# A change to a kernel

A Trainium2 kernel in raw Bass. Each change is traced through the code before it is run; then its result is given, and at the end why.

## The inputs

From the reference program:

~~~python
D_MODEL = 1024
BATCH = 1
SEQ = 512
DEPTH = 2
DEC_BATCH = 8
DEC_SEQ = 4
PAST_LEN = 2048
PAGE_SIZE = 128
N_EVEN = (DEPTH + 1) // 2
N_ODD = DEPTH // 2
CONV_K = 3
EPS = 1e-6
A_WIDTH = D_MODEL // 2
B_HEADS = 8
B_KV_HEADS = 2
B_GROUP = B_HEADS // B_KV_HEADS
B_HEAD_DIM = (D_MODEL // 2) // B_HEADS
WINDOW = 128
AB_SPLITS = [A_WIDTH, 2 * A_WIDTH, 3 * A_WIDTH, 3 * A_WIDTH + B_HEADS * B_HEAD_DIM,
             3 * A_WIDTH + (B_HEADS + B_KV_HEADS) * B_HEAD_DIM]
D_IN_AB = 3 * A_WIDTH + (B_HEADS + 2 * B_KV_HEADS) * B_HEAD_DIM
D_MIX_AB = A_WIDTH + B_HEADS * B_HEAD_DIM
C_HEADS = 8
C_DK = 128
C_DV = D_MODEL // C_HEADS
C_DK_T = C_HEADS * C_DK
C_DV_T = C_HEADS * C_DV
D_IN_C = 2 * C_DK_T + 2 * C_DV_T
HGRN_CHUNK = 64
D_FF = ((8 * D_MODEL // 3 + 255) // 256) * 256
kernel_name = 'hybrid_shortconv_swa_hgrn2_convffn_step'
_drawn_inputs = setup_inputs
def setup_inputs(seed: int = 0) -> dict:
    key = jax.random.key(seed)
    ks = jax.random.split(key, 24)
    f32 = jnp.float32
    def nrm(k, shape, scale=1.0):
        return scale * jax.random.normal(k, shape, f32)
    win_buf = min(WINDOW, PAST_LEN)
    return {
        'x_prompt': nrm(ks[0], (BATCH, SEQ, D_MODEL)),
        'x_sample': nrm(ks[1], (DEC_BATCH, DEC_SEQ, D_MODEL)),
        'state_conv_a': nrm(ks[2], (N_EVEN, DEC_BATCH, CONV_K - 1, A_WIDTH)),
        'cache_swa_k': nrm(ks[3], (N_EVEN, DEC_BATCH, win_buf, B_KV_HEADS, B_HEAD_DIM)),
        'cache_swa_v': nrm(ks[4], (N_EVEN, DEC_BATCH, win_buf, B_KV_HEADS, B_HEAD_DIM)),
        'state_hgrn': nrm(ks[5], (N_ODD, DEC_BATCH, C_HEADS, C_DK, C_DV), 0.3),
        'state_ffn_conv': nrm(ks[6], (DEPTH, DEC_BATCH, CONV_K - 1, D_FF), 0.5),
        'norm_mix_pre': 1.0 + nrm(ks[7], (DEPTH, D_MODEL), 0.02),
        'norm_mix_post': 1.0 + nrm(ks[8], (DEPTH, D_MODEL), 0.02),
        'norm_ffn_pre': 1.0 + nrm(ks[9], (DEPTH, D_MODEL), 0.02),
        'norm_ffn_post': 1.0 + nrm(ks[10], (DEPTH, D_MODEL), 0.02),
        'w_in_ab': nrm(ks[11], (N_EVEN, D_MODEL, D_IN_AB), D_MODEL ** -0.5),
        'conv_a_w': nrm(ks[12], (N_EVEN, CONV_K, A_WIDTH), CONV_K ** -0.5),
        'attn_sinks': nrm(ks[13], (N_EVEN, B_HEADS)),
        'w_out_ab': nrm(ks[14], (N_EVEN, D_MIX_AB, D_MODEL), D_MIX_AB ** -0.5),
        'w_in_c': nrm(ks[15], (N_ODD, D_MODEL, D_IN_C), D_MODEL ** -0.5),
        'hgrn_lb_logits': nrm(ks[16], (DEPTH, C_DK_T)),
        'hgrn_norm_g': 1.0 + nrm(ks[17], (N_ODD, C_DV), 0.02),
        'w_out_c': nrm(ks[18], (N_ODD, C_DV_T, D_MODEL), C_DV_T ** -0.5),
        'w_ffn_up': nrm(ks[19], (DEPTH, D_MODEL, 2 * D_FF), D_MODEL ** -0.5),
        'ffn_conv_w': nrm(ks[20], (DEPTH, CONV_K, D_FF), CONV_K ** -0.5),
        'w_ffn_down': nrm(ks[21], (DEPTH, D_FF, D_MODEL), D_FF ** -0.5),
    }
def setup_inputs(seed=0):
    import zlib
    import numpy as np
    out = dict(_drawn_inputs(seed))
    spreads = {}
    factors = {'norm_ffn_post': 2.914, 'hgrn_norm_g': 5.283}
    for name, (base, spread) in spreads.items():
        noise = np.random.default_rng([zlib.crc32(name.encode()), seed]).standard_normal(out[name].shape)
        drawn = base * np.exp(spread * noise) if base else spread * noise
        out[name] = __import__('jax').numpy.asarray(drawn.astype(out[name].dtype))
    for name, factor in factors.items():
        out[name] = (out[name] * factor).astype(out[name].dtype)
    return out
~~~

## The kernel

This version passes the check below. Parts that the changes do not touch are left out, as marked.

~~~python
from contextlib import ExitStack
import numpy as np
import concourse.bass as bass
from concourse import mybir
F32 = mybir.dt.float32
F32R = mybir.dt.float32r
I32 = mybir.dt.int32
ALU = mybir.AluOpType
ACT = mybir.ActivationFunctionType
AX_X = mybir.AxisListType.X
P = 128
D = 1024
TP, NB, TS = 512, 8, 4
T = TP + NB * TS
H = T // 2
KD = D // P
A_W = 512
CA = A_W // P
WIN = 128
NBLK = TP // WIN
HD = 64
GRP = 4
# ... lines 23 to 31 left out
NEG = -1e30
PHASES = [("in_ab", 18, 8), ("out_ab", 8, 8), ("up0", 2 * KF, 8), ("down0", 2 * KD, KFH),
          ("in_c", 4 * HEADS, 8), ("out_c", 8, 8), ("up1", 2 * KF, 8), ("down1", 2 * KD, KFH)]
UNIT0, TILE0, _n, _t = {}, {}, 0, 0
for _name, _units, _kt in PHASES:
    UNIT0[_name], TILE0[_name] = _n, _t
# ... lines 38 to 48 left out
MIX_PRE, MIX_POST, FFN_PRE, FFN_POST = range(4)
def gain_col(kind, layer):
    return V_GAIN + (kind * 2 + layer) * KD
# ... lines 52 to 54 left out
    first = (kt + 1) // 2
    return n, h, (0, first)[h], (first, kt - first)[h]
HALF = (KFH + 1) // 2 * P
class Steps:
    def __init__(self, sem):
        self.sem, self.n = sem, 0
    def mark(self, ins):
        ins.then_inc(self.sem, 1)
        self.n = self.n + 1
    def wait(self, eng):
        eng.wait_ge(self.sem, self.n)
# ... lines 66 to 70 left out
    bias = np.where(ok[:, None], -slopes[None, :, None] * dist[:, None], NEG).astype(np.float32)
# ... lines 72 to 90 left out
def build(nc, dram):
    ctx = ExitStack()
    def sb(name, shape, dt=F32, at=ctx):
        return at.enter_context(nc.sbuf_tensor(name, shape, dt))
    def bank(name):
        return ctx.enter_context(nc.psum_tensor(name, [P, 512], F32))
    def sem(name):
        return ctx.enter_context(nc.semaphore(name))
    with ctx:
        x = sb("x", [P, KD, T])
        rstd = sb("rstd", [P, T])
        S = [sb(f"scratch{i}", [P, T]) for i in range(4)]
        vec = sb("vec", [P, NV])
        lb = sb("lb", [P, 8, HEADS])
        eps = sb("eps", [P, 1])
        arrival = sb("arrival", [P, 6])
        ones = sb("ones", [P, P])
# ... lines 108 to 119 left out
        with ExitStack() as at:
            mix = sb("mix", [P, KD, T], F32, at)
            over = sb("mix_rest", [P, KD, T], F32, at)
            with ExitStack() as a:
                y_hi = sb("y_hi", [P, KD, T], F32R, a)
                y_lo = sb("y_lo", [P, KD, T], F32R, a)
                with ExitStack() as b:
# ... lines 127 to 134 left out
                    bias = sb("bias", [P, 8, 2 * WIN], F32, b)
# ... lines 136 to 143 left out
                with ExitStack() as b:
# ... lines 145 to 148 left out
                    AT = sb("AT", [P, TP], F32, b)
# ... lines 150 to 165 left out
        acc = [ctx.enter_context(nc.psum_tensor(f"acc{i}", [P, 2, 512], F32)) for i in range(2)]
        A = [bank(f"aux{i}") for i in range(4)]
        raw_ready = [sem(f"raw_ready{i}") for i in range(4)]
        hi_ready = sem("hi_ready")
        lo_ready = sem("lo_ready")
        half_done = sem("half_done")
        evac = sem("evac")
        x_in = [sem(f"x_in{k}") for k in range(KD)]
        const_in = sem("const_in")
        const_a = sem("const_a")
        const_c = sem("const_c")
# ... lines 177 to 182 stand in the diff
        h_ready = sem("h_ready")
# ... lines 184 to 190 stand in the diff
        tap_ready = sem("tap_ready")
        conv_done = sem("conv_done")
        act_done = sem("act_done")
        gate_ready = sem("gate_ready")
        g_hi_ready = sem("g_hi_ready")
        g_ready = sem("g_ready")
        act_step, dve_step, pool_step = sem("act_step"), sem("dve_step"), sem("pool_step")
        qbd_ready, kc_ready = sem("qbd_ready"), sem("kc_ready")
        vT_done, vT_copied = sem("vT_done"), sem("vT_copied")
        s_done, s_biased, p_exp, p_sum, p_ready = [sem(n) for n in
                                                   ("s_done", "s_biased", "p_exp", "p_sum", "p_ready")]
        pT_done, pT_copied, o_done, yb_hi, yb_lo = [sem(n) for n in
# ... lines 203 to 210 left out
        def tile(name, i):
            return TILE0[name] + i + 1
        def tok2(ap):
            return ap.rearrange("p (a b) -> p a b", a=2)
        def sample(ap, n=TS):
            return ap.rearrange("p (b t) -> p b t", b=NB)
        acc_v = [a[:, :, 0:H] for a in acc]
        block = ctx.enter_context(nc.Block())
        @block.sync
        def _(sp_q):
# ... lines 221 to 227 left out
            def unit(name, u, i):
                n, kt_ = UNIT0[name] + u, half_of(2 * UNIT0[name])[3] + half_of(2 * UNIT0[name] + 1)[3]
                if not isinstance(i, int) or n + 4 * i >= 4:
                    sp_q.wait_ge(lo_ready, 2 * (n + 4 * i) - 6)
                src = dram["w_" + name]
                sp_q.dma_start(raw[n % 4][:, 0:kt_ * P], src[u + 4 * i, :, :]
                               ).then_inc(raw_ready[n % 4], 16)
            for name, units, kt_ in PHASES:
                if name == "in_ab":
                    for u in range(units):
                        unit(name, u, 0)
                        if u == 3:
                            sp_q.dma_start(kc[:, :, 0:WIN], dram["kcT"]).then_inc(const_a, 16)
                            sp_q.dma_start(vc[:], dram["vc"].rearrange("b k f -> k b f")).then_inc(const_a, 16)
                            sp_q.dma_start(bias[:], dram["c_bias"]).then_inc(const_a, 16)
                            sp_q.dma_start(bias_s[:], dram["c_bias_s"]).then_inc(const_a, 16)
                    continue
# ... lines 245 to 250 stand in the diff
                n, half_, _, kts = half_of(m + off if isinstance(off, int) else m)
                slot = n % 2
                pe.wait_ge(lo_ready, m + 1 + off)
                for k in range(kts):
                    cols = slice(half_ * HALF + k * P, half_ * HALF + (k + 1) * P)
                    kk_ = kt_base + k
                    if tile_waits is not None:
                        pe.wait_ge(*tile_waits(kk_))
                    passes = [(w_hi, moving[0]), (w_hi, moving[1]), (w_lo, moving[0])]
                    for q, (w, mv) in enumerate(passes):
                        for t in range(2):
                            mm = pe.matmul(acc[out][:, t, 0:H], w[slot][:, cols], mv[:, kk_, t * H:(t + 1) * H],
# ... lines 263 to 272 stand in the diff
            def values_transposed(part):
                if part == 0:
                    pe.wait_ge(evac, tile("in_ab", 5))
                    for n in range(NBLK):
                        mm = pe.transpose(A[2][:, n * P:(n + 1) * P], v_sb[:, n * P:(n + 1) * P], ident[:])
                else:
# ... lines 279 to 281 left out
                    for b in range(4):
                        c = TP + (b0 + b) * TS
                        mm = pe.transpose(A[4 - part][0:TS, b * P:(b + 1) * P], v_sb[:, c:c + TS], ident[:])
                mm.then_inc(vT_done, 1)
            def sample_scores():
# ... lines 287 to 289 left out
                for b in range(NB):
                    r = 32 * (b % 4)
                    mm = pe.matmul(A[b // 4][r:r + 32, 0:WIN + TS], qbd[:, b, :], kc[:, b, :], start=True, stop=True)
                mm.then_inc(s_done, 1)
            def sample_probs_transposed():
                pe.wait_ge(p_ready, 1)
                pe.wait_ge(vT_copied, 3)
                for c in range(2):
                    pe.transpose(A[2][:, c * P:(c + 1) * P], pr_s[:, c, 0:WIN], ident[:])
                    mm = pe.transpose(A[3][0:TS, c * P:(c + 1) * P], pr_s[:, c, WIN:WIN + TS], ident[:])
                mm.then_inc(pT_done, 1)
            def sample_out():
                pe.wait_ge(pT_copied, 2)
                for b in range(NB):
                    r = 32 * (b % 4)
                    pe.matmul(A[2][:, 32 * b:32 * b + 32], vc[:, b, :], pT_s[:, b // 4, r:r + 32], start=True, stop=False)
                    mm = pe.matmul(A[2][:, 32 * b:32 * b + 32], vnew[:, b, :], pT_n[:, b // 4, r:r + 32],
                                   start=False, stop=True)
                mm.then_inc(o_done, 1)
            def scores(s):
# ... lines 310 to 313 left out
                for j in range(GRP):
                    mm = pe.matmul(A[j // 2][:, (j % 2) * 256 + lo_k:(j % 2) * 256 + 256],
# ... lines 316 to 318 left out
            def probs_transposed(s):
# ... lines 320 to 323 left out
                for c in range(1 if s < 2 else 0, 2):
                    for j in range(GRP):
                        mm = pe.transpose(A[2 + c][:, j * P:(j + 1) * P], pr[s % 2][:, j, c * WIN:(c + 1) * WIN], ident[:])
                mm.then_inc(pT_done, 1)
            def attention_out(s):
                n, g = divmod(s, 2)
                pe.wait_ge(pT_copied, 2 * s + 4)
                first = 1 if n == 0 else 0
                for c in range(first, 2):
                    mm = pe.matmul(A[2][64 * g:64 * g + 64, :], vtok[:, n - 1 + c, 64 * g:64 * g + 64], pT[:, c, :],
                                   start=c == first, stop=c == 1)
                mm.then_inc(o_done, 1)
# ... lines 336 to 343 left out
            pe.wait_ge(const_in, 64)
            for u in range(18):
                if u >= 2:
                    pe.wait_ge(evac, u - 1)
# ... lines 348 to 354 stand in the diff
            def out_phase(name, moving, norm, ready):
                for i in range(2):
# ... lines 357 to 362 stand in the diff
                stats(norm)
            def yb_ready(k):
                return (g_ready, k + 1) if k < CA else (yb_lo, 9)
            out_phase("out_ab", (y_hi, y_lo), 1, yb_ready)
            def ffn(layer):
                name = f"up{layer}"
                norm = 2 + 4 * layer
                def up(i, peeled_first):
                    for u in range(4):
                        pe.wait_ge(evac, TILE0[name] + u - 1 + 4 * i)
# ... lines 373 to 379 stand in the diff
                    up(i, False)
                name = f"down{layer}"
# ... lines 382 to 387 stand in the diff
                            for e in range(2):
                                half(2 * (UNIT0[name] + 2 * tile + r) + e, 8 * i, tile, (g_hi, g_lo),
                                     KFH * r + 6 * e, r == 0 and e == 0, r == 1 and e == 1)
                down(0, True)
                with pe.Fori(1, KD // 2) as i:
                    down(i, False)
                stats(norm + 1)
            ffn(0)
            def levels(hd, which):
                b = (1, 2, 3, 0, 1)[which]
                lhs, rhs = (E2, E1) if which == 0 else (lev[which - 1], lev[which - 1])
                for c in range(NCH):
                    cs = slice(c * CH, (c + 1) * CH)
                    mm = pe.matmul(A[b][:, cs], lhs[:, cs], rhs[:, cs], start=True, stop=True)
                mm.then_inc(C["al_done"], 1)
            def hgrn_tick(t, prev, cur):
                if prev is not None:
# ... lines 405 to 423 left out
                    if t == 3:
# ... lines 425 to 427 left out
                        for c in range(NCH):
                            cs = slice(c * CH, (c + 1) * CH)
                            mm = pe.matmul(A[3][:, cs], vt[:, c, :], AT[:, cs], start=True, stop=c == 0)
                            if c:
                                mm = pe.matmul(A[3][:, cs], Sst[:, c - 1, :], qG[:, cs], start=False, stop=True)
                        pe.matmul(A[2][:, 0:NB * TS], vt_s[:], AT_s[:], start=True, stop=False,
                                  skip_group_check=True)
                        for b in range(NB):
                            mm = pe.matmul(A[2][:, b * TS:(b + 1) * TS], S0[:, b, :], qG[:, TP + b * TS:TP + (b + 1) * TS],
# ... lines 437 to 443 left out
                if cur is not None:
# ... lines 445 to 457 left out
                    if t == 7:
# ... lines 459 to 461 left out
                        for c in range(NCH):
                            mm = pe.matmul(A[2][:, c * P:(c + 1) * P], kt[:, c, :], vt[:, c, :], start=True, stop=True)
                        mm.then_inc(C["u_done"], 1)
                        pe.wait_ge(C["vbd_ready"], cur + 1)
                        pe.matmul(A[3][:, :], kt_s[:], vbd[:, 0:4, :], start=True, stop=True
                                  ).then_inc(C["us_done"], 1)
            def head(hd, prev, first):
                for u in range(4):
                    pe.wait_ge(evac, TILE0["in_c"] + u - 1 + 4 * hd)
# ... lines 471 to 477 stand in the diff
            with pe.Fori(1, HEADS) as hd:
                head(hd, hd - 1, False)
            for t in range(5):
# ... lines 481 to 486 left out
        def _(act):
            step = Steps(act_step)
            def split(m, off):
                s = m + off if isinstance(off, int) else m
# ... lines 491 to 493 left out
                if h_ == 0:
                    act.wait_ge(raw_ready[n % 4], 16 * ((m // 2) // 4 + 1) + (off * 2))
                if not isinstance(off, int) or s >= 4:
# ... lines 497 to 520 stand in the diff
            for k in range(KD):
                act.wait_ge(x_in[k], 16)
                act.activation(h_hi[:, k, :], x[:, k, :], ACT.Copy, scale=vec[:, gain_col(MIX_PRE, 0) + k:
                                                                          gain_col(MIX_PRE, 0) + k + 1]
# ... lines 525 to 531 stand in the diff
                    for c in range(2):
                        act.activation(pr_s[:, c, :], pr_s[:, c, :], ACT.Exp, bias=sm_s[:, 0, c:c + 1],
                                       accum_out=sm_s[:, 1, c:c + 1])
                    act.activation(sm_s[:, 3, :], sm_s[:, 2, :], ACT.Exp).then_inc(p_exp, 1)
                    return
                w = slice(WIN, 2 * WIN) if s < 2 else slice(0, 2 * WIN)
                z = sm[:, s % 2]
                for j in range(GRP):
                    act.activation(pr[s % 2][:, j, w], pr[s % 2][:, j, w], ACT.Exp, bias=z[:, 0, j:j + 1],
                                   accum_out=z[:, 1, j:j + 1])
                act.activation(z[:, 3, :], z[:, 2, :], ACT.Exp).then_inc(p_exp, 1)
# ... lines 543 to 555 left out
            def attention_hi(s):
                act.wait_ge(o_done, s + 2)
                if s < 0:
                    for g in range(2):
                        r = slice(64 * g, 64 * g + 64)
                        src = A[2][r, 0:256].rearrange("p (b c) -> p b c", b=NB)[:, :, 16 * g:16 * g + 16]
# ... lines 562 to 582 left out
            for m in range(36):
# ... lines 584 to 591 left out
                if m >= 12 and r == 5:
                    act.wait_ge(evac, tile("in_ab", 8 + 3 * c))
# ... lines 594 to 596 left out
                if m == 12:
                    act.wait_ge(evac, tile("in_ab", 4))
                    act.dma_start(dram["o_kp"], k_sb[:, TP - WIN:TP]).then_inc(stored, 16)
                    act.wait_ge(kc_ready, 1)
                    act.wait_ge(const_a, 64)
                    act.dma_start(dram["o_ks"], kc[:, :, TS:TS + WIN]).then_inc(stored, 16)
                    act.wait_ge(vT_copied, 3)
                    act.dma_start(dram["o_vp"], vtok[:, NBLK - 1, :]).then_inc(stored, 16)
                    act.dma_start(dram["o_vs"][:, 0:WIN - TS, :].rearrange("b k f -> k b f"), vc[TS:WIN, :, :]
# ... lines 606 to 619 stand in the diff
                    for to, name in ((masks, "c_masks"), (mask_s, "c_mask_s"), (own, "c_own"), (keep, "c_keep")):
                        act.dma_start(to[:], dram[name]).then_inc(const_c, 16)
                    act.dma_start(S0[:], dram["state0"][0, :, :, :]).then_inc(state0_in, 16)
                pre = (post + 1) // 2
                if pre == 4:
                    return
                with act.Fori(0, KD // 2) as i:
                    normed(pre, gain_col(pre_kind, layer), i)
# ... lines 628 to 630 left out
            def ffn(layer):
                name = f"up{layer}"
                def up(i, s_off, first=False):
                    for u in range(2):
                        pair = CA + KF * layer + u + 2 * i
                        for t in range(4):
# ... lines 637 to 647 left out
                            if t == 3:
                                act.wait_ge(evac, tile(name, 2 * u + 1) + 4 * i)
                                act.copy(g_hi[:, u + 2 * i, :], S[3][:]).then_inc(g_hi_ready, 1)
                up(0, 0, True)
                act.preload_act_table_set("gelu_apprx_tanh_and_others")
                with act.Fori(1, KF // 2 - 1) as i:
                    up(i, 0)
                up(KF // 2 - 1, 8 * (KF // 2 - 1))
                name = f"down{layer}"
                def down(i, s_off):
# ... lines 658 to 668 stand in the diff
            act.activation(lb[:, 1:3, :], lb[:, 1:3, :], ACT.Exp).then_inc(C["lb_done"], 1)
            STEPS_C = 6
            def hgrn_tick(t, prev, cur):
                if prev is not None:
                    if t == 0:
                        act.wait_ge(C["gn_ready"], prev + 1)
                        step.mark(act.activation(sg[:], sg[:], ACT.Exp, scale=-1.0))
                        step.wait(act)
                        step.mark(act.activation(sg[:], sg[:], ACT.Ln, bias=1.0))
                        step.wait(act)
                        act.activation(sg[:], sg[:], ACT.Exp, scale=-1.0).then_inc(C["sg_ready"], 1)
                    if t == 1:
                        act.wait_ge(C["snew_ready"], 2 * prev + 2)
                        act.dma_start(dram["o_ss"][prev, :, :, :], Snew[:]).then_inc(state_out, 16)
                        act.dma_start(dram["o_sp"][prev, :, :], Sst[:, NCH - 1, :]).then_inc(state_out, 16)
# ... lines 684 to 690 left out
                    if t == 4:
                        act.wait_ge(C["ostat_done"], prev + 1)
                        for z in range(2):
                            step.mark(act.activation(S[3][:, z * H:(z + 1) * H], A[z][:, 0:H], ACT.Ln, bias=eps[:],
                                                       scale=1.0 / P))
# ... lines 696 to 754 left out
        def _(dve):
# ... lines 756 to 765 left out
            def col(c, k):
                return vec[:, c + k:c + k + 1] if isinstance(k, int) else vec[:, bass.ds(k + c, 1)]
# ... lines 768 to 840 left out
            def attention_lo(s):
                dve.wait_ge(yb_hi, s + 2)
                if s < 0:
                    for g in range(2):
                        r = slice(64 * g, 64 * g + 64)
                        src = A[2][r, 0:256].rearrange("p (b c) -> p b c", b=NB)[:, :, 16 * g:16 * g + 16]
                        src = src.rearrange("p b (j t) -> p b j t", j=GRP)
                        hi, lo = [y[r, CA:KD, TP:T].rearrange("p j (b t) -> p b j t", b=NB) for y in (y_hi, y_lo)]
# ... lines 849 to 860 left out
            lower_bounds_a()
            for m in range(36):
                split(m + 4, 0)
                u = m // 2
# ... lines 865 to 871 stand in the diff
                        dve.scalar_tensor_tensor(tok2(q_sb[:, u, :]), src, HD ** -0.5, r2, ALU.mult, ALU.mult
                                                 ).then_inc(evac, 1)
                    elif u < 6:
                        dve.tensor_tensor(tok2((k_sb, v_sb)[u - 4][:]), src, r2, ALU.mult).then_inc(evac, 1)
                    elif r == 0:
                        if c:
                            dve.wait_ge(g_ready, c)
                        dve.tensor_tensor(tok2(S[0][:]), src, r2, ALU.mult).then_inc(evac, 1)
                    elif r == 1:
                        dve.wait_ge(gate_ready, 2 * c + 1)
                        dve.tensor_tensor(tok2(S[3][:]), src, tok2(S[0][:]), ALU.mult).then_inc(evac, 1)
                    else:
                        dve.wait_ge(gate_ready, 2 * c + 2)
                        dve.tensor_tensor(tok2(S[0][:]), src, tok2(S[1][:]), ALU.mult).then_inc(evac, 1)
# ... lines 886 to 894 left out
            def out_tile(u_done, out, k):
                dve.wait_ge(half_done, u_done)
                dve.tensor_copy(tok2(mix[:, k, :]), acc_v[out]).then_inc(evac, 1)
            def out_phase(name):
                for k in range(KD):
                    for e in range(2):
# ... lines 901 to 919 stand in the diff
                name = f"up{layer}"
                def up(i, s_off, first=False):
                    for u in range(2):
                        j = u + 2 * i
                        pair = CA + KF * layer + j
                        w = V_CONVF + layer * 3 * KF
                        for t in range(4):
                            split(2 * UNIT0[name] + 4 * u + t + 4 + s_off, 8 * i if s_off == 0 else 0)
# ... lines 928 to 934 stand in the diff
                                conv(S[0], col(w, j), col(w + KF, j), pair, pair)
                            if t == 3:
                                dve.wait_ge(half_done, 2 * UNIT0[name] + 4 * u + 4 + 8 * i)
                                dve.wait_ge(gate_ready, pair + CA + 1)
                                dve.tensor_tensor(tok2(S[3][:]), acc_v[1], tok2(S[2][:]), ALU.mult).then_inc(evac, 1)
# ... lines 940 to 942 left out
                base = step.n
                up(0, 0, True)
                per = step.n - base
                base = step.n
# ... lines 947 to 982 left out
            def hgrn_tick(t, prev, cur):
# ... lines 984 to 1007 left out
                                          ).then_inc(C["oy_lo"], 1)
                if cur is None:
                    return
# ... lines 1011 to 1017 stand in the diff
                    dve.wait_ge(evac, tile("in_c", 0) + 4 * cur)
                    dve.tensor_scalar(S[0][:], S[0][:], -80.0, None, ALU.max).then_inc(C["fl_ready"], 1)
                if t == 2:
                    dve.wait_ge(C["sig_ready"], cur + 1)
                    one_lb = lb[:, 7, cur:cur + 1] if isinstance(cur, int) else lb[:, 7, bass.ds(cur, 1)]
                    low = lb[:, 6, cur:cur + 1] if isinstance(cur, int) else lb[:, 6, bass.ds(cur, 1)]
                    dve.scalar_tensor_tensor(kk[:], S[0][:], one_lb, S[1][:], ALU.mult, ALU.mult)
                    step.mark(dve.tensor_scalar(S[1][:], S[1][:], one_lb, low, ALU.mult, ALU.add))
                    step.wait(dve)
                    dve.tensor_scalar(S[1][:], S[1][:], F_FLOOR, None, ALU.max).then_inc(C["ff_ready"], 1)
                    dve.wait_ge(C["lf_ready"], cur + 1)
                    dve.tensor_tensor_scan(G[:], keep[:], S[1][:], 0.0, ALU.mult, ALU.add).then_inc(C["G_ready"], 1)
                if t == 3:
                    dve.tensor_tensor(tok2(qn[:]), src, r2, ALU.mult).then_inc(evac, 1)
# ... lines 1032 to 1088 left out
            base, STEPS_C = step.n, 4
# ... lines 1090 to 1094 left out
            assert step.n == base + STEPS_C * (HEADS - 1), step.n - base
# ... lines 1096 to 1099 left out
            ffn(1)
        @block.gpsimd
        def _(pool):
            pool.memset(ones[:], 1.0).then_inc(set_up, 1)
# ... lines 1104 to 1125 stand in the diff
                    pool.wait_ge(conv_done, count)
                step.mark(pool.tensor_copy(sp[:, :, 0:2], state()))
                step.mark(pool.tensor_copy(sp[:, :, 2:2 + TS], sample(src[:, TP:T])))
# ... lines 1129 to 1135 stand in the diff
            pool.wait_ge(set_up, 3)
            for g in range(2):
                r = slice(64 * g, 64 * g + 64)
                if g:
# ... lines 1140 to 1142 left out
            pool.wait_ge(evac, tile("in_ab", 4))
# ... lines 1144 to 1158 left out
            for m in range(12, 36):
                c, r = divmod(m - 12, 6)
                if r == 1:
                    pool.wait_ge(evac, tile("in_ab", 6 + 3 * c))
                    pool.tensor_tensor(S[0][:], S[0][:], rstd[:], ALU.mult).then_inc(gate_ready, 1)
                if r == 3:
                    conv_side(S[3], lambda: st_a[:, c, :, :], lambda: tail_a[:, c, :], c, tile("in_ab", 7 + 3 * c))
                if r == 4:
                    pool.wait_ge(conv_done, c + 1)
# ... lines 1168 to 1177 stand in the diff
                    step.n = base + 3 * j
                    pair = CA + KF * layer + j
                    conv_side(S[0], lambda: st_f[:, layer, j, :, :], lambda: tail_f[:, layer, j, :], pair,
                              tile(f"up{layer}", 0) + 2 * j)
                    pool.wait_ge(act_done, KF * layer + j + 1)
# ... lines 1183 to 1193 stand in the diff
                    pool.wait_ge(C["sg_ready"], prev + 1)
                    pool.tensor_tensor(sg[:], sg[:], gn[:], ALU.mult).then_inc(C["gs_ready"], 1)
                if cur is not None:
                    pool.wait_ge(C["kd_exp"], cur + 1)
                    pool.tensor_tensor(kd[:], kd[:], kk[:], ALU.mult).then_inc(C["kd_ready"], 1)
                if prev is not None:
# ... lines 1200 to 1202 left out
                if cur is not None:
# ... lines 1204 to 1223 left out
            pool.wait_ge(half_done, 2 * UNIT0["in_c"])
            pool.memset(AT[:], 0.0).then_inc(set_up, 1)
            pool.memset(AT_s[:], 0.0).then_inc(set_up, 1)
            hgrn(None, 0)
            with pool.Fori(1, HEADS) as hd:
                hgrn(hd - 1, hd)
# ... lines 1230 to 1239 stand in the diff
            pool.dma_start(dram["o_ca"], tail_a[:]).then_inc(stored_late, 16)
# ... lines 1241 to 1251 stand in the diff
    f = {k: np.asarray(v) for k, v in a.items()}
    xt = np.concatenate([f["x_prompt"][0], f["x_sample"].reshape(NB * TS, D)], 0).T
    def units(w, cols, kt=8):
        out = []
        for r0, c in cols:
            blk = w[r0:r0 + kt * P, c] if isinstance(c, np.ndarray) else w[r0:r0 + kt * P, c:c + P]
# ... lines 1258 to 1274 left out
    def cols(v):
# ... lines 1276 to 1292 left out
def kernel(**inputs):
# ... lines 1294 to 1296 left out
    arrays, dram = {}, {}
    for name, a in {**_layouts(inputs), **shape_tables()}.items():
        a = np.ascontiguousarray(a)
        arrays["in_" + name] = a
        dram[name] = nc.dram_tensor("in_" + name, a.shape, mybir.dt.from_np(a.dtype), kind="ExternalInput").ap()
    for name, shape in _OUTS.items():
        dram[name] = nc.dram_tensor(name, shape, F32, kind="ExternalOutput").ap()
# ... lines 1304 to 1316 left out
~~~

## The check

Each version is built for the chip and then run in the instruction-level simulator with its race detector on. The run must end, and the outputs must be finite and agree with the reference within bounds. A version can fail by a data race, a semaphore race, a deadlock, NaN or inf, wrong values, a read of memory that it has not written, or a refusal by the build. The simulator fills memory that was never written with NaN and refuses most reads of bytes that still belong to an earlier tile. The race detector takes semaphore waits and drains, with what follows from them, as order. Queue order serves between TensorE's matmuls and transposes, except in the row-tile case below; on another engine it does not order a compute instruction's write after an earlier compute instruction's read, whatever the distance. It also counts as data races, when nothing orders them, two engines on one PSUM bank and 32-partition quadrant, reads included; two matmuls from different row tiles of one tiling mode into one bank and quadrant; and two Pool instructions in which different Q7 cores both read or both write the same 16 partitions, the cores being counted from each operand's start partition. A wait on an engine's compute instruction covers its earlier compute instructions. Most reads of SBUF or PSUM bytes last written under another tensor's name are refused, padding included.

## Change 1, to the kernel above

~~~diff
--- before.py
+++ after.py
@@ -177,6 +177,7 @@
         state0_in = sem("state0_in")
         stored = sem("stored")
         stored_late = sem("stored_late")
+        x_out = sem("x_out")
         state_out = sem("state_out")
         set_up = sem("set_up")
         h_hi_ready = sem("h_hi_ready")
@@ -184,7 +185,7 @@
         x_new = sem("x_new")
         sq_ready = sem("sq_ready")
         sq_added = sem("sq_added")
-        ssq_clear = sem("ssq_clear")
+        mix_scaled = sem("mix_scaled")
         stat_done = sem("stat_done")
         rstd_ready = sem("rstd_ready")
         sp_ready = sem("sp_ready")
@@ -245,6 +246,10 @@
                 with sp_q.Fori(0, units // 4) as i:
                     for u in range(4):
                         unit(name, u, i)
+            for k in range(KD):
+                sp_q.wait_ge(x_new, 3 * KD + k + 1)
+                sp_q.dma_start(dram["o_x"][:, k, :], x[:, k, :]).then_inc(x_out, 16)
+            sp_q.wait_ge(x_out, 16 * KD)
         @block.tensor
         def _(pe):
             def half(m, off, out, moving, kt_base, start, stop, tile_waits=None):
@@ -263,10 +268,13 @@
                                            start=start and k == 0 and q == 0, stop=stop and k == kts - 1 and q == 2)
                 mm.then_inc(half_done, 1)
             def stats(norm):
-                pe.wait_ge(sq_added, KD * (norm + 1))
-                for t in range(2):
-                    mm = pe.matmul(A[t][:, 0:H], ones[:], S[2][:, t * H:(t + 1) * H], start=True, stop=True)
-                mm.then_inc(stat_done, 1)
+                for src, ready, count in ((S[2], sq_added, KD - 1), (S[1], sq_ready, KD)):
+                    pe.wait_ge(ready, count * (norm + 1))
+                    for t in range(2):
+                        mm = pe.matmul(A[t][:, 0:H], ones[:], src[:, t * H:(t + 1) * H], start=src is S[2],
+                                       stop=src is S[1])
+                        if src is S[1]:
+                            mm.then_inc(stat_done, 1)
             def tile_ready(norm):
                 return lambda k: (h_ready, KD * norm + k + 1)
             h = (h_hi, h_lo)
@@ -348,7 +356,7 @@
                 for e in range(2):
                     m = 2 * u + e
                     half(m, 0, u % 2, h, 4 * e, e == 0, e == 1, tile_ready(0) if u == 0 else None)
-                    if m == 1:
+                    if m == 2:
                         stats(0)
                     for f in extra.get(m, []):
                         f()
@@ -357,6 +365,8 @@
                     for u in range(4):
                         tile = 4 * i + u
                         pe.wait_ge(evac, TILE0[name] + tile - 1)
+                        if tile >= 2:
+                            pe.wait_ge(sq_ready, KD * norm + tile - 1)
                         for e in range(2):
                             m = 2 * (UNIT0[name] + tile) + e
                             half(m, 0, u % 2, moving, 4 * e, e == 0, e == 1, ready if tile == 0 else None)
@@ -373,7 +383,7 @@
                         for e in range(2):
                             half(2 * (UNIT0[name] + u) + e, 8 * i, u % 2, h, 4 * e, e == 0, e == 1,
                                  tile_ready(norm // 2) if peeled_first and u == 0 else None)
-                            if peeled_first and u == 0 and e == 1:
+                            if peeled_first and u == 1 and e == 0:
                                 stats(norm)
                 up(0, True)
                 with pe.Fori(1, KF // 2) as i:
@@ -382,6 +392,8 @@
                 def down(i, peeled_first):
                     for tile in range(2):
                         pe.wait_ge(evac, TILE0[name] + tile - 1 + 2 * i)
+                        if not peeled_first:
+                            pe.wait_ge(sq_ready, KD * (norm + 1) + tile - 1 + 2 * i)
                         for r in range(2):
                             if peeled_first and tile == 0:
                                 pe.wait_ge(g_ready, CA + KF * layer + (KFH, KF)[r])
@@ -471,7 +483,7 @@
                     for e in range(2):
                         half(2 * (UNIT0["in_c"] + u) + e, 8 * hd, u % 2, h, 4 * e, e == 0, e == 1,
                              tile_ready(2) if first and u == 0 else None)
-                        if first and u == 0 and e == 1:
+                        if first and u == 1 and e == 0:
                             stats(4)
                         hgrn_tick(2 * u + e, prev, hd)
             head(0, None, True)
@@ -497,24 +509,24 @@
                     act.wait_ge(half_done, m - 3 + off)
                 cols = slice(kt0 * P, (kt0 + kts) * P)
                 act.copy(w_hi[n % 2][:, h_ * HALF:h_ * HALF + kts * P], raw[n % 4][:, cols]).then_inc(hi_ready, 1)
-            def squares(src, count, e, buffer_wait=True):
-                if buffer_wait and (not isinstance(count, int) or count >= 2):
-                    act.wait_ge(sq_added, count - 1)
-                act.activation(S[e][:], src(), ACT.Square).then_inc(sq_ready, 1)
+            def buffer_free(norm, k):
+                if not isinstance(k, int) or (KD - 1) * norm + k >= 2:
+                    act.wait_ge(sq_added, (KD - 1) * norm - 1 + k)
             def norm_root(norm, out):
-                act.wait_ge(stat_done, norm + 1)
                 for t in range(2):
-                    step.mark(act.activation(out[:, t * H:(t + 1) * H], A[t][:, 0:H], ACT.Ln, bias=eps[:], scale=1.0 / D))
-                step.wait(act)
-                act.activation(out[:], out[:], ACT.Exp, scale=-0.5).then_inc(rstd_ready, 1)
+                    cols = slice(t * H, (t + 1) * H)
+                    act.wait_ge(stat_done, 2 * norm + t + 1)
+                    step.mark(act.activation(out[:, cols], A[t][:, 0:H], ACT.Ln, bias=eps[:], scale=1.0 / D))
+                    step.wait(act)
+                    act.activation(out[:, cols], out[:, cols], ACT.Exp, scale=-0.5).then_inc(rstd_ready, 1)
             def normed(pre, col, i):
                 for e in range(2):
                     k = 2 * i + e
-                    act.wait_ge(sq_added, KD * 2 * pre + k - 1)
+                    buffer_free(2 * pre, k)
                     act.wait_ge(x_new, KD * (pre - 1) + 1 + k)
                     act.activation(h_hi[:, k, :], x[:, k, :], ACT.Copy, scale=vec[:, bass.ds(k + col, 1)]
                                    ).then_inc(h_hi_ready, 1)
-                    squares(lambda: x[:, k, :], KD * 2 * pre + k, e, False)
+                    act.activation(S[e][:], x[:, k, :], ACT.Square).then_inc(sq_ready, 1)
             act.preload_act_table_set("natural_log_exp_and_others")
             act.wait_ge(set_up, 3)
             act.wait_ge(const_in, 64)
@@ -525,7 +537,8 @@
                                ).then_inc(h_hi_ready, 1)
                 if k < 4:
                     split(k, 0)
-                squares(lambda: x[:, k, :], k, k % 2)
+                buffer_free(0, k)
+                act.activation(S[k % 2][:], x[:, k, :], ACT.Square).then_inc(sq_ready, 1)
             def exps(s):
                 act.wait_ge(p_sum, 2 * s + 3)
                 if s < 0:
@@ -606,14 +619,15 @@
                                   ).then_inc(stored, 16)
                     act.dma_start(dram["o_vs"][:, WIN - TS:WIN, :].rearrange("b k f -> k b f"), vnew[:]
                                   ).then_inc(stored, 16)
-            def out_tile(count, norm, k, e):
-                act.wait_ge(evac, count)
-                squares(lambda: mix[:, k, :], KD * norm + k, e)
+            def out_tile(u_done, norm, k, e):
+                act.wait_ge(half_done, u_done)
+                buffer_free(norm, k)
+                act.activation(tok2(S[e][:]), acc_v[e], ACT.Square).then_inc(sq_ready, 1)
             def out_phase(name, norm):
                 for k in range(KD):
                     for e in range(2):
                         split(2 * (UNIT0[name] + k) + e + 4, 0)
-                    out_tile(tile(name, k), norm, k, k % 2)
+                    out_tile(2 * (UNIT0[name] + k) + 2, norm, k, k % 2)
             def boundary(post, pre_kind, layer):
                 norm_root(post, S[3])
                 if post == 3:
@@ -658,11 +672,11 @@
                     for e in range(2):
                         for t in range(4):
                             split(2 * UNIT0[name] + 4 * e + t + 4 + s_off, 8 * i if s_off == 0 else 0)
-                        out_tile(tile(name, e) + 2 * i, 3 + 4 * layer, 2 * i + e, e)
+                        out_tile(2 * UNIT0[name] + 4 * e + 4 + 8 * i, 3 + 4 * layer, 2 * i + e, e)
                 with act.Fori(0, KD // 2 - 1) as i:
                     down(i, 0)
+                act.preload_act_table_set("natural_log_exp_and_others")
                 down(KD // 2 - 1, 8 * (KD // 2 - 1))
-                act.preload_act_table_set("natural_log_exp_and_others")
                 boundary(3 + 4 * layer, MIX_PRE, 1)
             ffn(0)
             act.wait_ge(C["lb_ready"], 1)
@@ -865,7 +879,7 @@
                 if m % 2:
                     dve.wait_ge(half_done, m + 1)
                     if u == 0:
-                        dve.wait_ge(rstd_ready, 1)
+                        dve.wait_ge(rstd_ready, 2)
                     src, r2 = acc_v[u % 2], tok2(rstd[:])
                     c, r = divmod(u - 6, 3)
                     if u < 4:
@@ -901,19 +915,31 @@
                         split(2 * (UNIT0[name] + k) + e + 4, 0)
                     out_tile(2 * (UNIT0[name] + k) + 2, k % 2, k)
             def boundary(post, layer, pre_kind, pre_layer):
-                dve.wait_ge(rstd_ready, post + 1)
+                dve.wait_ge(rstd_ready, 2 * (post + 1))
                 pre = (post + 1) // 2
-                kind = MIX_POST if post % 4 == 1 else FFN_POST
-                pg = gain_col(kind, layer)
-                base = step.n
-                with dve.Fori(0, KD) as k:
-                    step.n = base + k
-                    step.mark(dve.scalar_tensor_tensor(mix[:, k, :], mix[:, k, :], col(pg, k), S[3][:], ALU.mult, ALU.mult))
-                    step.wait(dve)
-                    dve.tensor_tensor(x[:, k, :], x[:, k, :], mix[:, k, :], ALU.add).then_inc(x_new, 1)
+                pg = gain_col(MIX_POST if post % 4 == 1 else FFN_POST, layer)
+                def add(k):
+                    dve.scalar_tensor_tensor(x[:, k, :], mix[:, k, :], col(pg, k), x[:, k, :], ALU.mult, ALU.add
+                                             ).then_inc(x_new, 1)
+                def lo(k):
                     if pre < 4:
                         h_lo_tile(pre, k, gain_col(pre_kind, pre_layer))
-                step.n = base + KD
+                def tile_pair(i):
+                    step.mark(dve.tensor_tensor(mix[:, 2 * i, :], mix[:, 2 * i, :], S[3][:], ALU.mult))
+                    if not isinstance(i, int):
+                        lo(2 * i - 1)
+                    step.wait(dve)
+                    add(2 * i)
+                    dve.wait_ge(mix_scaled, KD // 2 * (pre - 1) + 1 + i)
+                    add(2 * i + 1)
+                    lo(2 * i)
+                tile_pair(0)
+                base = step.n
+                with dve.Fori(1, KD // 2) as i:
+                    step.n = base + i - 1
+                    tile_pair(i)
+                step.n = base + KD // 2 - 1
+                lo(KD - 1)
             out_phase("out_ab")
             boundary(1, 0, FFN_PRE, 0)
             def ffn(layer):
@@ -928,7 +954,7 @@
                             if t == 1:
                                 dve.wait_ge(half_done, 2 * UNIT0[name] + 4 * u + 2 + 8 * i)
                                 if first and u == 0:
-                                    dve.wait_ge(rstd_ready, 3 + 4 * layer)
+                                    dve.wait_ge(rstd_ready, 2 * (3 + 4 * layer))
                                 dve.wait_ge(sp_ready, pair)
                                 dve.tensor_tensor(tok2(S[0][:]), acc_v[0], tok2(rstd[:]), ALU.mult).then_inc(evac, 1)
                             if t == 2:
@@ -1011,7 +1037,7 @@
                 if t % 2:
                     dve.wait_ge(half_done, 2 * UNIT0["in_c"] + t + 1 + 8 * cur)
                     if isinstance(cur, int) and cur == 0 and t == 1:
-                        dve.wait_ge(rstd_ready, 5)
+                        dve.wait_ge(rstd_ready, 10)
                 src, r2 = acc_v[u % 2], tok2(rstd[:])
                 if t == 1:
                     dve.tensor_tensor(tok2(S[0][:]), src, r2, ALU.mult).then_inc(evac, 1)
@@ -1104,22 +1130,35 @@
             pool.memset(eps[:], EPS).then_inc(set_up, 1)
             pool.memset(qbd[:], 0.0).then_inc(set_up, 1)
             step = Steps(pool_step)
-            def clear_sum(norm):
-                if norm:
-                    pool.wait_ge(stat_done, norm)
-                pool.memset(S[2][:], 0.0).then_inc(ssq_clear, 1)
-            def add_squares(norm):
-                base = KD * norm
-                pool.wait_ge(ssq_clear, norm + 1)
-                def add(i):
-                    for e in range(2):
-                        pool.wait_ge(sq_ready, base + e + 1 + 2 * i)
-                        if norm or e or not isinstance(i, int):
-                            pool.wait_ge(sq_added, base + e + 2 * i)
-                        pool.tensor_tensor(S[2][:], S[2][:], S[e][:], ALU.add).then_inc(sq_added, 1)
-                add(0)
-                with pool.Fori(1, KD // 2) as i:
-                    add(i)
+            def add_squares(norm, post=False):
+                def scale(i):
+                    k = 2 * i + 1
+                    pool.tensor_tensor(mix[:, k, :], mix[:, k, :], S[3][:], ALU.mult).then_inc(mix_scaled, 1)
+                def add(k):
+                    pool.wait_ge(sq_ready, KD * norm + 1 + k)
+                    pool.wait_ge(sq_added, (KD - 1) * norm + k)
+                    e = k % 2 if isinstance(k, int) else 0
+                    pool.tensor_tensor(S[2][:], S[2][:], S[e][:], ALU.add).then_inc(sq_added, 1)
+                if post:
+                    pool.wait_ge(rstd_ready, 2 * norm)
+                    scale(0)
+                    scale(1)
+                if norm < 8:
+                    if norm:
+                        pool.wait_ge(stat_done, 2 * norm)
+                    pool.wait_ge(sq_ready, KD * norm + 2)
+                    pool.tensor_tensor(S[2][:], S[0][:], S[1][:], ALU.add).then_inc(sq_added, 2)
+                if post:
+                    scale(2)
+                if norm < 8:
+                    add(2)
+                    add(3)
+                if post:
+                    scale(3)
+                if norm < 8:
+                    add(4)
+                    add(5)
+                    add(6)
             def conv_side(src, state, tail, count, input_out):
                 pool.wait_ge(evac, input_out)
                 if not isinstance(count, int) or count:
@@ -1129,7 +1168,6 @@
                 step.wait(pool)
                 step.mark(pool.tensor_copy(tail(), src[:, TP - 2:TP]))
                 pool.tensor_copy(state(), sp[:, :, TS:TS + 2]).then_inc(sp_ready, 1)
-            clear_sum(0)
             add_squares(0)
             pool.wait_ge(const_in, 64)
             pool.wait_ge(evac, tile("in_ab", 3))
@@ -1168,10 +1206,8 @@
                     pool.tensor_tensor(S[1][:], S[1][:], rstd[:], ALU.mult).then_inc(gate_ready, 1)
                 for s in steps_of.get(m, []):
                     normalise(s)
-            clear_sum(1)
             add_squares(1)
-            clear_sum(2)
-            add_squares(2)
+            add_squares(2, post=True)
             def ffn(layer):
                 base = step.n
                 with pool.Fori(0, KF) as j:
@@ -1183,11 +1219,8 @@
                     pool.tensor_tensor(S[2][:], S[2][:], rstd[:], ALU.mult).then_inc(gate_ready, 1)
                 step.n = base + 3 * KF
                 pool.wait_ge(evac, tile(f"up{layer}", 2 * KF - 1))
-                clear_sum(3 + 4 * layer)
                 add_squares(3 + 4 * layer)
-                if layer == 0:
-                    clear_sum(4)
-                    add_squares(4)
+                add_squares(4 + 4 * layer, post=True)
             ffn(0)
             def hgrn(prev, cur):
                 if prev is not None:
@@ -1230,10 +1263,8 @@
             hgrn(HEADS - 1, None)
             pool.wait_ge(C["osq_ready"], HEADS)
             pool.wait_ge(C["ostat_done"], HEADS)
-            clear_sum(5)
             add_squares(5)
-            clear_sum(6)
-            add_squares(6)
+            add_squares(6, post=True)
             ffn(1)
             pool.wait_ge(sp_ready, CA + 2 * KF)
             step.wait(pool)
@@ -1241,11 +1272,8 @@
             pool.dma_start(dram["o_cs"], st_a[:]).then_inc(stored_late, 16)
             pool.dma_start(dram["o_fp"], tail_f[:]).then_inc(stored_late, 16)
             pool.dma_start(dram["o_fs"], st_f[:]).then_inc(stored_late, 16)
-            for k in range(KD):
-                pool.wait_ge(x_new, 4 * KD - KD + k + 1)
-                pool.dma_start(dram["o_x"][:, k, :], x[:, k, :]).then_inc(stored_late, 16)
             pool.wait_ge(stored, 16 * 5)
-            pool.wait_ge(stored_late, 16 * (4 + KD))
+            pool.wait_ge(stored_late, 16 * 4)
             pool.wait_ge(state_out, 32 * HEADS)
 INPUTS = {}
 def _layouts(a):
~~~

### Trace

1. The diff, hunk by hunk.
   - Declarations: `x_out` is new, and `mix_scaled` replaces `ssq_clear`.
   - SP: takes over the eight `o_x` stores, each waiting on `x_new`, counted by `x_out`.
   - `stats`: four matmuls, S[2] with start and then S[1] with stop, into A[0] and A[1]. `stat_done` rises by 2 per norm.
   - PE: `stats(0)` moves to m == 2, and the other peeled stats move half a unit later. The out and down phases get new waits on `sq_ready` before reusing acc.
   - ACT: `buffer_free` replaces the old wait inside `squares`. `norm_root` works by halves, so `rstd_ready` rises by 2 per norm. `out_tile` squares `acc_v[e]` directly. One table preload moves.
   - DVE: the `rstd_ready` counts double. `boundary` adds by tile pairs and waits on `mix_scaled`.
   - Pool: no clear. The first add is S[0]+S[1] with increment 2, then five adds. It scales the odd mix tiles by S[3] and drops its `o_x` stores.

2. Sum counts. Each norm gives 2 + 5 = 7 increments of `sq_added`. `add(k)` waits for 7*norm + k: k=2 needs 2 and the first add gave 2; k=6 needs 6, and `add(5)` gave the sixth. `stats` waits for 7*(norm+1), then for `sq_ready` 8*(norm+1), which is tile 7 in S[1]. Tile 7 may overwrite S[1] after `sq_added` 7*norm + 6, and `add(5)`, the last S[1] reader, is that increment. The counts close.

3. Start of a norm. Does k=0 overwrite S[0] while the previous norm's `add(6)` reads it? `buffer_free` only gives 7*norm - 1. For the post-to-pre step, ACT has passed `stat_done` in `norm_root`, and PE had waited for all seven increments of `sq_added`, so S[0] and S[1] are free. Pool rewrites S[2] after `stat_done` 2*norm, which covers both halves.

4. PSUM group. A[0] receives start on the S[2] pass, A[1] likewise, then both accumulate. They are different banks, so neither start clears the other's bits. ACT reads A[0] after count 2*norm+1, set by A[0]'s final matmul, while PE may still write A[1]. No bank is shared at that moment.

5. `then_inc(sq_added, 2)` on a compute instruction. The Trainium skill's overview page gives compute semaphores an increment of 1. No printed line shows the builder refusing a 2, so this stays a small build risk.

6. acc reuse by PE. ACT is now a reader of acc, so does PE overwrite too early? In `out_phase`, tile 2 waits for `sq_ready` 8*norm + 1, the square of tile 0 in the same acc; tile 7 waits for 8*norm + 6, the square of tile 5. In `down`, i=1 tile 0 waits for 8*(norm+1) + 1, tile 0's square. The following `up` or `in_c` starts behind `tile_ready`, which follows DVE's `h_lo`, ACT's `h_hi` and so every earlier square. PE against ACT closes.

7. DVE against ACT on acc. Which order exists between the two readers? DVE: `dve.wait_ge(half_done, u_done)` then `dve.tensor_copy(tok2(mix[:, k, :]), acc_v[out]).then_inc(evac, 1)`. ACT: `act.wait_ge(half_done, u_done)`, `buffer_free(norm, k)`, then `act.activation(tok2(S[e][:]), acc_v[e], ACT.Square)`.
   - In `out_ab`, k=0, both wait for 2*(UNIT0["out_ab"]) + 2 = 38, since "in_ab" has 18 units. Both then read acc[0], columns 0..H of both banks, on all 128 partitions.
   - The removed line was `act.wait_ge(evac, count)`, which had put ACT behind DVE and on SBUF `mix`. Nothing replaces it.

8. Indirect order for that pair. ACT runs `split` for m+4 twice, then squares tile 0. DVE runs its own two `split` calls, then copies tile 0. A DVE split that needs ACT's hi part is ordered behind ACT's splits of the same k, which come before the square. The next one that could cover the square belongs to k=1, after DVE's copy of k=0.
   - In the other direction, `buffer_free(1, 0)` waits for `sq_added` 6, already reached in norm 0. At k=2 it waits for 8, raised to 9 by Pool's first add, which depends on ACT's squares and never on the `evac` of tile 2. PE's halves 37 and 38 precede either read.
   - No path leads from copy k to square k or back. A middle tile, k=3, has the same shape on acc[1] at count 44, as does k=7 at 52.

9. Weight of that pair. The Trainium skill's PSUM page says two engines on one bank and quadrant collide with reads against reads included, and that a ScalarE read with a VectorE read raised it. The check counts the same. Partitions are identical and banks are identical, so neither a different quadrant nor a different bank saves it. The `down` phases repeat the pair: ACT's count `2 * UNIT0[name] + 4 * e + 4 + 8 * i` is the end of the same tile. DVE's `down` lines are left out, but `out_ab` suffices.

10. mix tiles. Does Pool scale an odd tile before DVE copied it? `scale(0)` to `scale(2)` touch tiles 1, 3 and 5; PE's tile 7 waited for `evac` of tiles 0..5 before `stats`, and S[3] follows that. `scale(3)` touches tile 7, and comes after `add(3)`, which needs `x_new` through ACT, so DVE is already in `boundary`. For norm 8, `add` is skipped, so `scale(3)` follows only `rstd_ready` 16. There DVE's copy of tile 7 is ordered by neither PE (its tile 7 waits for tile 5 only) nor ACT's square. If the left-out `down` lines add no order, a second race stands there, later than step 7.

11. Deadlock in `boundary`. DVE i=1 needs `mix_scaled` 2, given up front. i=2 needs `scale(2)`, behind `sq_ready` of tiles 0 and 1, whose `x_new` is raised at i=0. i=3 needs `scale(3)`, behind tiles 2 and 3, raised at i=1. No cycle.

12. Stores. SP waits for `x_new` 24 + k + 1 per tile and for 16*8 at the end. Pool's remaining count is 4 stores at 16. Both close.

13. Ranking. The first fault met is the unordered pair of step 7 at `out_ab`, tile 0: ACT's Square and DVE's copy read the same two banks after one `half_done` count. It holds on every schedule, because no wait links them. The norm 8 scale of mix tile 7 comes later and depends partly on unseen lines. The increment of 2 is only a small chance of a refusal. The forecast is a data race by PSUM bank conflict.

Verdict before the run: it fails with a data race (chance of passing: 4 in 100).

### Result

The version failed with a data race.

~~~text
PsumBankConflict: PSUM bank conflict (core 0): DVE READ(acc0) and the earlier Activation READ(acc0) both use PSUM bank 0, partitions 0-31, and nothing orders them: the earlier instruction is Activation instruction #148 and engine DVE is only synchronized with Activation instructions through #147.
Prior Instruction I-5544 : ACT Activation wait:S[sq_added]>=6 out=[dt.float32@scratch0_set:[[544, 128], [1, 544]]] in=[dt.float32@acc0_set:[[1024, 128], [512, 2], [1, 272]], 0, 1, 0] func=ActivationFunctionType.Square  update:S[sq_ready]++1
Current Instruction I-7040 : DVE TensorCopy wait:S[half_done]>=38 out=[dt.float32@mix_set:[[4352, 128], [1, 544]]] in=[dt.float32@acc0_set:[[1024, 128], [512, 2], [1, 272]]]  update:S[evac]++1
~~~

## Trying a fix

Step 7: I-5544, ACT's Square after `sq_added`>=6, and I-7040, DVE's TensorCopy after `half_done`>=38, read acc0 bank 0 unordered. ACT needs `evac` of its tile before squaring, in `out_phase` and `down` alike; this order also covers the norm 8 case of step 10.

~~~diff
--- before.py
+++ after.py
@@ -620,6 +620,6 @@
                     act.dma_start(dram["o_vs"][:, WIN - TS:WIN, :].rearrange("b k f -> k b f"), vnew[:]
                                   ).then_inc(stored, 16)
-            def out_tile(u_done, norm, k, e):
-                act.wait_ge(half_done, u_done)
+            def out_tile(count, norm, k, e):
+                act.wait_ge(evac, count)
                 buffer_free(norm, k)
                 act.activation(tok2(S[e][:]), acc_v[e], ACT.Square).then_inc(sq_ready, 1)
@@ -628,5 +628,5 @@
                     for e in range(2):
                         split(2 * (UNIT0[name] + k) + e + 4, 0)
-                    out_tile(2 * (UNIT0[name] + k) + 2, norm, k, k % 2)
+                    out_tile(tile(name, k), norm, k, k % 2)
             def boundary(post, pre_kind, layer):
                 norm_root(post, S[3])
@@ -673,5 +673,5 @@
                         for t in range(4):
                             split(2 * UNIT0[name] + 4 * e + t + 4 + s_off, 8 * i if s_off == 0 else 0)
-                        out_tile(2 * UNIT0[name] + 4 * e + 4 + 8 * i, 3 + 4 * layer, 2 * i + e, e)
+                        out_tile(tile(name, e) + 2 * i, 3 + 4 * layer, 2 * i + e, e)
                 with act.Fori(0, KD // 2 - 1) as i:
                     down(i, 0)
~~~

Each Square now follows DVE's copy, and PE's `sq_ready` waits keep the next write to that acc behind both reads. The counts are those of the earlier kernel, and no copy waits for its own square, so no cycle appears. Squares from PSUM and the `sq_ready` waits stay. What remains is a fault hidden in left-out lines, such as the hgrn ticks that now precede `stats(4)`, or the increment of 2. A pass is likely. Chance of passing: 86 in 100.

The patched version passed the check.

The run confirms that ordering ACT's square after DVE's copy clears the report and that no deadlock follows; the patched version was not run on a chip. The patch cures the reported fault in `out_phase`. For `down` the same reading rests on DVE's left-out lines, which are taken to copy each tile with `out_tile`, and no run tested the `down` hunk alone. It gives up the overlap of the two reads. The square's source in `acc_v` and PE's `sq_ready` waits stay.

## Why change 1 failed

The deciding rule is the check's and that of the Trainium skill's PSUM page: two engines on one bank and 32-partition quadrant conflict when nothing orders them, reads against reads included. Before the change, the `evac` wait together with a source in `mix` kept ACT off acc.

A chip would be harmed whenever the reads overlap, which one shared release makes likely: the page reports `PSUM_COLLISION` and mostly wrong data. This kernel was not run on a chip.

The trace in hindsight. Step 7 decided it, with step 8 excluding an indirect order and step 9 naming the read-against-read rule.

Step 5's doubt is settled for the build: the version was built and simulated, and the patched version passes with `then_inc(sq_added, 2)`.

Step 10's second race, `mix` tile 7 at norm 8, rested partly on the left-out `down` lines of DVE and was not reported. The patched version orders it in any case: tile 7's square waits for `evac`, and `stats` and `rstd_ready` 16 follow that square. Step 9's repeat in `down` rested on the same left-out lines, and no run reported it.

To carry over. When a change makes a second engine read a PSUM tile directly instead of its SBUF copy, look for an order between the two readers themselves, by a direct wait or through other engines, unless they use different banks or different quadrants. A shared wait on the matmul orders neither, and the guard against PE overwriting the bank does not cover reads against reads.
